# A change to a kernel

A Trainium2 kernel in raw Bass. Each change is traced through the code before it is run; then its result is given, and at the end why.

## The inputs

From the reference program:

~~~python
D_MODEL = 1024
BATCH = 1
SEQ = 256
DEPTH = 1
DEC_BATCH = 8
DEC_SEQ = 1
PAST_LEN = 2048
PAGE_SIZE = 128
CONV_DIM = D_MODEL
CONV_W = 3
HEAD_DIM = 64
N_HEADS = D_MODEL // HEAD_DIM
N_KV = max(N_HEADS // 8, 1)
GROUP = N_HEADS // N_KV
WINDOW = 128
ATTN_BLOCK = 128
ATTN_SCALE = HEAD_DIM ** -0.5
N_BUCKETS = 32
MAX_DISTANCE = 128
NEG_INF = -1e30
N_EXPERTS = 32
TOP_K = 4
D_EXPERT = D_MODEL
SWIGLU_ALPHA = 1.702
SWIGLU_LIMIT = 7.0
MOE_BLOCK = 128
EPS = 1e-5
IN_SPLITS = (CONV_DIM, CONV_DIM, CONV_DIM, N_HEADS * HEAD_DIM, N_KV * HEAD_DIM, N_KV * HEAD_DIM, D_MODEL, D_MODEL)
IN_DIM = sum(IN_SPLITS)
kernel_name = 'hybrid_shortconv_swa_moe_step'
_drawn_inputs = setup_inputs
def setup_inputs(seed: int = 0) -> dict:
    key = jax.random.key(seed)
    ks = jax.random.split(key, 24)
    def nrm(k, shape, s):
        return jax.random.normal(k, shape, jnp.float32) * s
    win_buf = min(WINDOW, PAST_LEN)
    return {
        'x_prompt': nrm(ks[0], (BATCH, SEQ, D_MODEL), 1.0),
        'x_sample': nrm(ks[1], (DEC_BATCH, DEC_SEQ, D_MODEL), 1.0),
        'state_conv': nrm(ks[2], (DEPTH, DEC_BATCH, CONV_W - 1, CONV_DIM), 1.0),
        'cache_k_win': nrm(ks[3], (DEPTH, DEC_BATCH, win_buf, N_KV, HEAD_DIM), 1.0),
        'cache_v_win': nrm(ks[4], (DEPTH, DEC_BATCH, win_buf, N_KV, HEAD_DIM), 1.0),
        'rel_bias': nrm(ks[5], (N_BUCKETS, N_HEADS), 0.5),
        'attn_norm_w': 1.0 + nrm(ks[6], (DEPTH, D_MODEL), 0.01),
        'w_in': nrm(ks[7], (DEPTH, D_MODEL, IN_DIM), D_MODEL ** -0.5),
        'conv_w': nrm(ks[8], (DEPTH, CONV_W, CONV_DIM), CONV_W ** -0.5),
        'q_norm_w': 1.0 + nrm(ks[9], (DEPTH, HEAD_DIM), 0.01),
        'k_norm_w': 1.0 + nrm(ks[10], (DEPTH, HEAD_DIM), 0.01),
        'sinks': nrm(ks[11], (DEPTH, N_HEADS), 0.5),
        'w_out': nrm(ks[12], (DEPTH, D_MODEL, D_MODEL), D_MODEL ** -0.5),
        'ffn_norm_w': 1.0 + nrm(ks[13], (DEPTH, D_MODEL), 0.01),
        'w_router': nrm(ks[14], (DEPTH, D_MODEL, N_EXPERTS), D_MODEL ** -0.5),
        'b_router': nrm(ks[15], (DEPTH, N_EXPERTS), 0.01),
        'w_up': nrm(ks[16], (DEPTH, N_EXPERTS, D_MODEL, 2 * D_EXPERT), D_MODEL ** -0.5),
        'b_up': nrm(ks[17], (DEPTH, N_EXPERTS, 2 * D_EXPERT), 0.01),
        'w_down': nrm(ks[18], (DEPTH, N_EXPERTS, D_EXPERT, D_MODEL), D_EXPERT ** -0.5),
        'b_down': nrm(ks[19], (DEPTH, N_EXPERTS, D_MODEL), 0.01),
    }
def setup_inputs(seed=0):
    import zlib
    import numpy as np
    out = dict(_drawn_inputs(seed))
    spreads = {}
    factors = {'q_norm_w': 8.0,
     'k_norm_w': 4.485,
     'sinks': 41.36,
     'b_up': 8.0,
     'b_down': 8.0,
     'b_router': 2.928}
    for name, (base, spread) in spreads.items():
        noise = np.random.default_rng([zlib.crc32(name.encode()), seed]).standard_normal(out[name].shape)
        drawn = base * np.exp(spread * noise) if base else spread * noise
        out[name] = __import__('jax').numpy.asarray(drawn.astype(out[name].dtype))
    for name, factor in factors.items():
        out[name] = (out[name] * factor).astype(out[name].dtype)
    return out
~~~

## The kernel

This version passes the check below. Parts that the changes do not touch are left out, as marked.

~~~python
from contextlib import ExitStack
import numpy as np
import concourse.bass as bass
from concourse import mybir
from concourse.alu_op_type import AluOpType as ALU
F32 = mybir.dt.float32
BF16 = mybir.dt.bfloat16
I32 = mybir.dt.int32
ACT = mybir.ActivationFunctionType
AX = mybir.AxisListType
D = 1024
SEQ, DEC = 256, 8
NT = SEQ + DEC
KT = D // 128
HD, NKV, GROUP = 64, 2, 8
NH = NKV * GROUP
WIN = 128
REV = 4 * WIN + 1
NBUCKET, MAXDIST = 32, 128
NE, TOPK = 32, 4
FF = 1024
EPS = 1e-5
NEG = -1e30
ALPHA, LIMIT = 1.702, 7.0
TOK = [(0, 128), (128, 128), (256, DEC)]
CAP = 64
PASSES = -(-NT // CAP)
PAIRS = NE // 2
SLOTS = 6
SLOT = 4096
W_IN_CHUNKS, W_OUT_CHUNKS = 13, 2
FIRST_CHUNKS = W_IN_CHUNKS + W_OUT_CHUNKS
ROWS = 4
UP_CHUNKS, DOWN_CHUNKS = 4, 2
PAIR_CHUNKS = UP_CHUNKS + DOWN_CHUNKS
SINGLE = {10: 0, 11: 1}
FIRST_PLACE = {0: 0, 1: 1, 2: 2, 3: 3, 4: 4, 5: 5, 6: 6, 7: 7, 8: 0, 9: 1}
FIRST_ORDER = [0, 1, 11, 2, 3, 10, 7, "8a", 4, "6a", 5, "6b", "refill"]
AHEAD = 7
FIRST_PIECES = [1, 1, 1, 1, 1, 1, 2, 2, 3, 3, 1, 1]
MOVED_BEFORE = {9: 1, 12: 2, 13: 3}
HALF_FREED = FIRST_CHUNKS + 1
FREED = {j: HALF_FREED + n + 1 for n, j in enumerate(FIRST_PLACE)}
UNIT = [1, 2, 3, 0]
UNITS_KEPT = len(UNIT)
ODD, EVEN = 0, -PAIR_CHUNKS
assert 2 * PAIR_CHUNKS % UNITS_KEPT == 0
PAIRS2_TURNS = 2 * PAIR_CHUNKS // UNITS_KEPT
# ... lines 49 to 56 stand in the diff
def filled(c):
    return sum(32 * (n > 0) for n in range(c + 1) if place(n) == place(c))
def before(c, what="w"):
    r = RING.index((what, c)) - SLOTS
    return RING[r][1] + 1 if r >= 0 else 0
def slot(c, s):
    return 100 * c + s
XIN, BG, CG, QC, KC_, VC_, GC, GA = 0, 1024, 2048, 3072, 4096, 4224, 4352, 5376
C_ID, C_IOTA, C_SEL, C_BLK, C_TRI, C_ONE, C_BUCKET, C_N = 0, 128, 193, 227, 355, 483, 611, 739
V_ANORM, V_FNORM, V_CONV, V_QN, V_KN, V_N = 0, 8, 16, 40, 41, 42
def constants():
    c = np.zeros((128, C_N), np.float32)
    p = np.arange(128)
    c[:, C_ID:C_ID + 128] = np.eye(128)
    c[:, C_BLK:C_BLK + 128] = (p[:, None] // HD) == (p[None, :] // HD)
    c[:, C_TRI:C_TRI + 128] = p[:, None] < p[None, :]
    c[:, C_ONE:C_ONE + 128] = 1.0
    c[:, C_IOTA:C_IOTA + CAP + 1] = np.arange(CAP + 1)
    rel = np.arange(128)
    exact = NBUCKET // 2
    far = exact + (np.log(np.maximum(rel, 1).astype(np.float32) / np.float32(exact))
                   / np.float32(np.log(MAXDIST / exact)) * np.float32(NBUCKET - exact)).astype(np.int32)
    bucket = np.where(rel < exact, rel, np.minimum(far, NBUCKET - 1))
    c[0:NBUCKET, C_BUCKET:C_BUCKET + 128] = bucket[None, :] == np.arange(NBUCKET)[:, None]
    c[:, C_SEL:C_SEL + NE + 2] = (p[:, None] % NE) == np.arange(NE + 2)[None, :] % NE
    return c
def tile_list():
    tiles = [("k", 0, 0, 0), ("v", 0, 1, 0)]
    groups = [("q", 0), ("q", 1), ("cg", 0), ("xin", 0), ("bg", 0), ("gc", 0),
              ("cg", 1), ("xin", 1), ("bg", 1), ("gc", 1), ("ga", 0), ("ga", 1)]
    for c, (kind, half) in enumerate(groups):
        tiles += [(kind, c + 1, j, 4 * half + j) for j in range(4)]
    return tiles
TILES = tile_list()
# ... lines 91 to 97 stand in the diff
SECOND_TURNS = (slot(7, 1), slot(9, 4))
SPLIT_STEPS = [slot(9, 6), slot(10, 1), slot(10, 4)]
# ... lines 100 to 110 stand in the diff
             9: (slot(8, 1), slot(8, 2), slot(8, 3), slot(8, 4)),
             10: (slot(9, 1), slot(9, 2), slot(9, 6), slot(10, 0)),
             11: (slot(10, 0), slot(10, 1), slot(10, 3), slot(10, 4)),
             12: (slot(11, 2), slot(11, 3), slot(12, 1), slot(12, 2))}
def moves(u):
    blocks = [(0, qi, kj) for qi in range(4) for kj in range(4) if qi + kj >= 3]
    if UNITS[u][0]:
        blocks += [(1, qi, kj) for qi in range(4) for kj in range(4) if qi + kj <= 3]
    return blocks
def prob_column(u, b, qi, kj):
    j = 4 * b + kj - 3 + qi if UNITS[u][0] else kj
    return slice(32 * j, 32 * j + 32)
def moves_of(u, queue):
    return (moves(u)[::2], moves(u)[1::2])[queue] if u else (moves(u), [])[queue]
MOVED, SYNC_MOVED = ([16 * sum(len(moves_of(v, q)) for v in range(u + 1)) for u in range(len(UNITS))] for q in range(2))
BIAS_MOVES = 12
SPLITS = 3
def plan():
    after = {n: [] for n in range(len(TILES))}
    after.update({slot(c, s): [] for c in SEVEN for s in range(7)})
    after[0].append(("rstd", 0))
# ... lines 132 to 138 stand in the diff
        after[j + 1].append(("square_in", j))
    after[3].append(("v_rows", 0))
# ... lines 141 to 147 stand in the diff
    for n, step in enumerate(SIDE_MOVES):
        after[step].append(("side_move", n))
    for t in range(KT):
        after[FIRST_TAP_STEPS[t]].append(("first_tap", t))
        after[TAP_STEPS[t]].append(("taps", t))
    for n, step in enumerate(STATE_TAP_STEPS):
        after[step].append(("state_taps", n))
    for c in SEVEN:
        for n, step in enumerate(SUM_STEPS[c]):
            after[step].append(("sums", (c, n)))
    for n in after:
        for what in ("turn", "scores", "bias", "peak", "exp", "norm", "values"):
            for u, at in enumerate(UNIT_STEPS):
                if at[("scores", "bias", "peak", "exp", "norm", "turn", "values").index(what)] == n:
                    after[n].append((what, u))
    for n, step in enumerate(SECOND_TURNS):
        after[step].append(("turn", len(UNITS) + 1 + n))
    after[CONV_STEP].append(("conv_rows", 0))
    for n in range(SPLITS):
        after[SPLIT_STEPS[n]].append(("split", n))
    assert not any(after[n] for n in range(len(TILES)) if TILES[n][1] in SEVEN)
    steps = [("anorm", 0), ("s_cols", 0)]
    for n in range(len(TILES)):
        c = TILES[n][1]
        if c not in SEVEN:
            steps.append(("tile", n))
            steps += after[n]
        elif TILES[n][2] == 0:
            for s in range(7):
                steps.append(("slot", (c, s)))
                steps += after[slot(c, s)]
    return steps
STEPS = plan()
V_TURNED, K_TURNED, CACHE_TURNED, QUERIES_MOVED, CONV_TURNED = 1, 2, 3, 4, 5
TURNS = [(0, 0), (1, 0), (0, 1), (1, 1)]
RAW_TILES = 2
COLS = [(2, 0, 8), (0, 0, 4), (0, 4, 4), (1, 0, 4), (1, 4, 2), (1, 6, 2)]
BRANCH = [("out", (2, 0)), ("out", (0, 0)), ("x_cols", 0), ("rms", 2), ("out", (0, 1)), ("x_cols", 1), ("logits", 2),
          ("s_split", 0), ("out", (1, 0)), ("x_cols", 2), ("rms", 0), ("part", (0, 0, 6)), ("groups", 0), ("x_cols", 3),
          ("logits", 0), ("part", (0, 6, KT)), ("half", 0), ("part", (1, 0, 4)), ("count", 0), ("part", (1, 4, 6)),
          ("x_cols", 4), ("part", (1, 6, KT)), ("half", 1), ("ahead", 1), ("x_cols", 5), ("rms", 1), ("logits", 1),
          ("gather", 1), ("count", 1), ("gather", 2)]
FILLS_OF = {"slot": 0, "sides": 0, "sums": 0, "half": 0, "tile": 0, "square_in": 0, "side_move": 0, "q_inverse": 0, "first_tap": 0, "taps": 0, "state_taps": 0, "split": 0, "qknorm": 0, "scores": 0, "bias": 0, "exp": 0, "norm": 0, "turn": 0, "peak": 0, "s_norm": 0, "s_exp": 0, "out": 0, "rms": 0,
            "v_rows": 0, "k_rows": 0, "state_cols": 0, "cache_cols": 0, "conv_rows": 0,
            "s_split": 0, "part": 0, "ahead": 0, "gather": 0, "s_scores": 2, "q_norm": 2}
FILL, _n = {}, 0
for _s in STEPS + BRANCH + [("x_turn", n) for n in range(4)]:
    _n += FILLS_OF.get(_s[0], 1)
    FILL[_s] = _n
PRE_FILLS = _n
PAIR_FILLS = 10
FIRST_FILLS, LAST_FILLS, REGATHER = 6, 7, 4
PAIR_BASE = PRE_FILLS + FIRST_FILLS - PAIR_FILLS
MAIN_FILLS = PRE_FILLS + FIRST_FILLS + PAIR_FILLS * (PAIRS - 2) + LAST_FILLS
OVER_BASE = MAIN_FILLS + REGATHER - PAIR_FILLS * PAIRS
OUTPUTS = [(0, 0), (1, 0), (0, 1), (1, 1)]
EARLY = {0: 2, 1: 2, 2: 2, 3: 2, 4: 2, 5: 4, 6: 2, 7: 2, 8: 2, 9: 2, 10: 2, 11: 2}
LAST_ROWS = {7: (2, 2), 8: (2, 2), 9: (2, 2), 10: (2, 2), 11: (2, 1, 1)}
HN_HALVES = [(0, 0), (1, 0), (0, 1), (1, 1)]
BY_ACT = ("cg", "gc", "ga")
TILE_FULL, DVE_TILES, ACT_TILES = {}, {}, {}
FULL, DVE_READ, ACT_DONE, GATED, GATED_BEFORE, UNITS_BEFORE = {}, {}, {}, {}, {}, {}
LAST = SEVEN[-1]
def counts():
    full = d = a = g = units = 0
    for what, n in STEPS:
        if what == "scores" and UNITS[n][0]:
            units = n + 1
        elif what == "tile":
            DVE_TILES[n], ACT_TILES[n] = d, a
            full += 1
            TILE_FULL[n] = full
            if TILES[n][0] in BY_ACT:
                a += 1
            else:
                d += 1
            g += TILES[n][0] in ("gc", "ga")
        elif what == "slot" and n[1] == 0:
            c = n[0]
            GATED_BEFORE[c] = g
            kind = TILES[2 + 4 * (c - 1)][0]
            gated = kind in ("gc", "ga")
            for s in range(7):
                full += 1
                FULL[c, s] = full
            for name in ("r1", "c11", "w", "c22", "c12", "c21"):
                if name != "c11" or kind in ("bg", "xin"):
                    d += 1
                    DVE_READ[c, name] = d
            for name in ("t1", "c11", "c22", "c12", "c21"):
                if name == "t1" or gated or name == "c11" and kind == "cg":
                    a += 1
                    ACT_DONE[c, name] = a
            for name in ("c22", "c12", "c11", "c21"):
                if gated:
                    g += 1
                    GATED[c, name] = g
        elif what == "slot" and n[1] == 4:
            UNITS_BEFORE[n[0]] = units
counts()
AFTER_XIN = [c for c in SEVEN if STEPS.index(("slot", (c, 0))) > STEPS.index(("sides", 4))]
def seven_before(u):
    chunks = [n[0] for what, n in STEPS[:STEPS.index(("scores", u))] if what == "slot" and n[1] == 6]
    return chunks[-1] if chunks and UNITS[u][0] else 0
after_seven = [seven_before(u) for u in range(len(UNITS))]
VECS = 4
class Count:
    def __init__(self, sem, base=0):
        self.sem, self.n = sem, base
    def next(self):
        self.n = self.n + 1
        return self.n
def build(nc, x_prompt, x_sample, state_conv, cache_k, cache_v, rel_bias, attn_norm_w, w_in, conv_w, q_norm_w,
          k_norm_w, sinks, w_out, ffn_norm_w, w_router, b_router, w_up, b_up, w_down, b_down, consts,
          y_prompt, y_sample, conv_prompt, k_prompt, v_prompt, conv_sample, k_sample, v_sample):
    with ExitStack() as ctx:
        def sb(name, shape, dt=F32):
            return ctx.enter_context(nc.sbuf_tensor(name, shape, dt))
        def sem(name):
            return ctx.enter_context(nc.semaphore(name))
        ring = sb("ring", [128, SLOTS, SLOT])
        x = sb("x", [128, 3, D])
        hn = sb("hn", [128, 3, D])
        cst = sb("cst", [128, C_N])
        rows = sb("rows", [128, 128])
        cols = sb("cols", [128, V_N])
        rb = sb("rb", [NBUCKET, NH])
        brouter = sb("brouter", [128, NE])
        fnorm = sb("fnorm", [128, KT])
        sink = sb("sink", [128, NKV, GROUP])
        conv_row = sb("conv_row", [128, D])
        state_c = sb("state_c", [128, KT, DEC, 2])
        keys = sb("keys", [128, 1024])
        v_row = keys[:, 0:384].rearrange("p (m f) -> p m f", m=3)
        kR = keys[:, 640:896]
        tmp = sb("tmp", [128, 2, NT])
        rt = sb("rt", [128, NT])
        stat = sb("stat", [128, 64])
        flag = sb("flag", [1, 4], I32)
        AREA = 8 * NT * 4 + KT * (NT + 2) + 2 * NT + 8 * sum(WIDTH) + 8 * WIDTH[1] + 2048 + KT * NT // 4
        area = sb("area", [128, AREA])
        class Area:
            def __init__(self, at):
                self.at = at
            def take(self, n):
                self.at += n
                assert self.at <= AREA
                return area[:, self.at - n:self.at]
        one = Area(0)
        hT = one.take(KT * NT).rearrange("p (k n) -> p k n", k=KT)
        yc = one.take(KT * NT).rearrange("p (k n) -> p k n", k=KT)
        ya = one.take(KT * NT).rearrange("p (k n) -> p k n", k=KT)
        cx = one.take(KT * (NT + 2)).rearrange("p (k n) -> p k n", k=KT)
        kT = one.take(NT)
        vT = one.take(NT)
        qT = one.take(KT * NT).rearrange("p (k n) -> p k n", k=KT)
        xw = qT
        rstd = tmp[:, 1, :]
        squares = [tmp[:, 0, :]] + 2 * [ya[:, 4 + n, :] for n in range(4)]
        q_rows = [cx[:, 6 + g, 2:] for g in range(2)]
        table = [one.take(8 * w).rearrange("p (h s) -> p h s", h=8) for w in WIDTH]
        prob = one.take(8 * WIDTH[1]).rearrange("p (h s) -> p h s", h=8)
        probT = one.take(2048).rearrange("p (b h q) -> p b h q", b=2, h=8)
        hn_flat = hn[:].rearrange("p m d -> p (m d)")
        k_cache = ya.rearrange("p k n -> p (k n)")[:, 0:1024].rearrange("p (b f) -> p b f", b=DEC)
        v_cache = hn_flat[:, 1024:2048].rearrange("p (b f) -> p b f", b=DEC)
        k_cacheT = hn_flat[:, 2048:3072].rearrange("p (b s) -> p b s", b=DEC)
        stab = sb("stab", [128, WIN])
        s_table = conv_row[:, 512:512 + NKV * (WIN + 1)].rearrange("p (kv s) -> p kv s", kv=NKV)
        s_q = conv_row[:, 772:836].rearrange("p (m r) -> p m r", m=2)
        s_prob = hn[:, 2, 0:512].rearrange("p (kv m s) -> p kv m s", kv=NKV, m=2)
        s_probT = hn[:, 2, 512:1024].rearrange("p (kv m r) -> p kv m r", kv=NKV, m=2)
        state_rows = conv_row[:, 0:KT * 32]
        state_blocks = conv_row[:, KT * 32:2 * KT * 32]
        vR = yc[:, 0, 0:SEQ]
# ... lines 323 to 334 left out
        BASE = 2 * KT * NT - SLOT
        at = [BASE + n * SLOT for n in range(4)]
        single = [area[:, at[2]:at[2] + SLOT], area[:, at[3]:at[3] + SLOT]]
# ... lines 338 to 341 left out
        two = Area(at[2])
# ... lines 343 to 354 left out
        assert two.at <= at[3]
        two.at = at[3]
# ... lines 357 to 360 left out
        assert two.at == at[3] + SLOT
# ... lines 362 to 369 left out
        def unit(u):
            if u < SLOTS // 2:
                return ring[:, 2 * u:2 * u + 2, :].rearrange("p a n -> p (a n)")
            return area[:, at[0]:at[0] + 2 * SLOT]
# ... lines 374 to 440 left out
        tile_free_dve = sem("tile_free_dve")
# ... lines 442 to 459 left out
        tap_ready = sem("tap_ready")
        quarters_made = sem("quarters_made")
# ... lines 462 to 589 left out
        def _(sp):
# ... lines 591 to 593 left out
            for n, (dst, src) in enumerate(w_in_chunk(0)):
# ... lines 595 to 599 left out
            for n, (dst, src) in enumerate(w_in_chunk(1)):
# ... lines 601 to 723 left out
            for b in range(PAIR_CHUNKS):
# ... lines 725 to 727 left out
                for h in range(2):
# ... lines 729 to 733 left out
                    for n, size in enumerate(LAST_ROWS[j]):
# ... lines 735 to 738 left out
            def store(fills):
                for k, (m, h) in enumerate(OUTPUTS):
# ... lines 741 to 771 left out
        def _(pool):
# ... lines 773 to 840 left out
            load_table(4)
            move_blocks(1)
            pool.wait_ge(misc_free, FILL["s_values", 0])
            for q in range(4):
                pool.dma_start(raw_up[32 * q:32 * q + 32], b_up[:, 512 * q:512 * q + 512]).then_inc(bias_loaded, 16)
                pool.dma_start(raw_down[32 * q:32 * q + 32], b_down[:, 256 * q:256 * q + 256]).then_inc(bias_loaded, 16)
            move_blocks(2)
            move_blocks(3)
            pool.wait_ge(blocks_turned, CONV_TURNED)
            for q in range(4):
                old, new = (conv_blocks[32 * q + a:32 * q + b].rearrange("p (t r) -> p t r", r=32) for a, b in ((22, 24), (24, 32)))
                pool.dma_start(conv_prompt[0, 0].rearrange("j (t q r) -> q j t r", q=4, r=32)[q], old).then_inc(stored, 16)
                pool.dma_start(conv_sample[0, :, 1, :].rearrange("b (t q r) -> q b t r", q=4, r=32)[q], new).then_inc(stored, 16)
            pool.wait_ge(misc_free, FILL["values", 3])
            pool.wait_ge(bias_cast, SPLITS)
            for c in range(3):
                rows_ = slice(32 * c, 32 * c + 32)
                for q in range(4):
                    part = slice(32 * q, 32 * q + 32)
                    pool.dma_start(bias_up[rows_, 512 * q:512 * q + 512], up_parts[part, c]).then_inc(bias_moved, 16)
                    pool.dma_start(bias_down[rows_, 256 * q:256 * q + 256], down_parts[c][part]).then_inc(bias_moved, 16)
            pool.wait_ge(stored, 16 * 11)
        @block.scalar
        def _(act):
            act.dma_start(x[:, 1, 0:512], x_prompt[0, 128:256, 0:512]).then_inc(x_loaded[1][0], 16)
            act.dma_start(ident, consts[:, C_ID:C_ID + 128]).then_inc(ident_loaded, 16)
            act.dma_start(rows[V_ANORM:V_ANORM + KT, :], attn_norm_w.rearrange("(k p) -> k p", p=128)).then_inc(anorm_loaded, 16)
            act.dma_start(x[:, 1, 512:D], x_prompt[0, 128:256, 512:D]).then_inc(x_loaded[1][1], 16)
            act.dma_start(rows[V_FNORM:V_FNORM + KT, :], ffn_norm_w.rearrange("(k p) -> k p", p=128)).then_inc(vecs_loaded, 16)
            act.dma_start(rows[V_CONV:V_CONV + 3 * KT, :], conv_w.rearrange("j (k p) -> (j k) p", p=128)).then_inc(vecs_loaded, 16)
            act.wait_ge(cleared, 1)
            nc.scalar.activation(stat[:, 63:64], stat[:, 62:63], ACT.Sqrt)
            act.wait_ge(x_loaded[1][0], 16)
            nc.scalar.activation(hn[:, 1, 0:512], x[:, 1, 0:512], ACT.Square, accum_out=stat[:, 1:2])
            act.wait_ge(x_sample_loaded, 16)
            nc.scalar.activation(hn[0:DEC, 2, :], x[0:DEC, 2, :], ACT.Square, accum_out=stat[0:DEC, 2:3])
            def raw_columns(h):
                act.wait_ge(x_halves, 2 * h + 2)
                for k in range(4):
                    o = 1024 + 512 * h + 128 * k
                    ins = nc.scalar.activation(xw[:, 4 * h + k, 128:256], pA[:, o:o + 128], ACT.Copy,
                                               scale=cols[:, V_ANORM + 4 * h + k:V_ANORM + 4 * h + k + 1])
                ins.then_inc(raw_act, 1)
            act.wait_ge(misc_free, FILL["anorm", 0])
            raw_columns(0)
            raw_columns(1)
            act.wait_ge(x_loaded[1][1], 16)
            nc.scalar.activation(hn[:, 1, 512:D], x[:, 1, 512:D], ACT.Square, accum_out=stat[:, 4:5]).then_inc(norm_sq, 1)
            act.wait_ge(norm_in, 1)
            nc.scalar.activation(stat[:, 8:11], stat[:, 8:11], ACT.Sqrt).then_inc(norm_rt, 1)
            act.dma_start(rev_sink, sinks.rearrange("(h a) -> h a", a=1)).then_inc(sink_col_loaded, 16)
            for kv in range(NKV):
                act.dma_start(sink[:, kv, :],
                              bass.AP(sinks.tensor, sinks.offset + kv * GROUP, [[0, 128], [1, GROUP]])).then_inc(sink_loaded, 16)
            sigs = 0
            for what, a in STEPS:
                if what == "square_in":
                    act.wait_ge(tile_free_dve, 1 if a == 0 else a + 2)
                    if a == 5:
                        act.wait_ge(misc_free, FILL["q_sum", 0])
                    src = kT if a == 0 else qT[:, a - 1, :]
                    nc.scalar.activation(squares[a], src, ACT.Square).then_inc(sq_ready, 1)
                elif what == "qknorm":
                    act.wait_ge(misc_free, FILL["square", 0])
                    nc.scalar.activation(squares[0], squares[0], ACT.Sqrt).then_inc(rt_out, 1)
                elif what == "q_sum":
                    act.wait_ge(misc_free, FILL["q_sum", a])
                    nc.scalar.activation(q_rows[a], q_rows[a], ACT.Sqrt).then_inc(rt_out, 1)
                elif what == "first_tap":
                    if a == 0:
                        act.wait_ge(v_moved, 16 * 16)
                        act.wait_ge(vnew_loaded, 16 * 4)
                        act.wait_ge(kv_stored, 16 * 16)
                    c = 4 if a < 4 else 8
                    if c in SEVEN:
                        act.wait_ge(quarters_made, 2 if a % 4 < 2 else 3)
                        act.wait_ge(tile_free_dve, DVE_READ[c, "c12"])
                    else:
                        act.wait_ge(tile_free_dve, DVE_TILES[TILES.index(("xin", c, a % 4, a))] + 1)
                    nc.scalar.activation(yc[:, a, 0:SEQ], cx[:, a, 0:SEQ], ACT.Copy,
                                         scale=cols[:, V_CONV + a:V_CONV + a + 1]).then_inc(tap_ready, 1)
                elif what == "side_move":
                    act.wait_ge(h_ready, KT + 4)
                    if a < 2:
                        act.wait_ge(scores_full, 2)
                        act.wait_ge(blocks_turned, QUERIES_MOVED)
                        nc.scalar.activation((side1, side2)[a], (early1, early2)[a], ACT.Copy).then_inc(sides_moved, 1)
                    else:
                        act.wait_ge(misc_free, FILL["s_values", 0])
                        nc.scalar.activation(in_pairs(side4), early4, ACT.Copy).then_inc(sides_moved, 1)
                elif what == "tile":
                    kind, _, _, t = TILES[a]
                    if kind == "cg":
                        act.wait_ge(tile_full, TILE_FULL[a])
                        nc.scalar.activation(cx[:, t, 2:], pB[:, a % 2, 0:NT], ACT.Copy).then_inc(tile_free_act, 1)
                    elif kind in ("gc", "ga"):
                        act.wait_ge(tile_full, TILE_FULL[a])
                        if sigs >= 2:
                            act.wait_ge(sig_used, sigs - 1)
                        else:
                            act.wait_ge(qk_normed, 1)
                        nc.scalar.activation(tmp[:, sigs % 2, :], pB[:, a % 2, 0:NT],
                                             ACT.Sigmoid).then_inc(tile_free_act, 1)
                        sigs += 1
                elif what == "slot":
                    c, s = a
                    gated = (c, "c22") in ACT_DONE
                    if s == 0:
                        act.wait_ge(tile_full, FULL[c, 0])
                        if c - 1 in SEVEN:
                            act.wait_ge(tile_free_dve, DVE_READ[c - 1, "w"])
                        elif GATED_BEFORE[c]:
                            act.wait_ge(sig_used, GATED_BEFORE[c])
                        else:
                            act.wait_ge(qk_normed, 1)
                        nc.scalar.activation(t1, pairs_of(bank_x), ACT.Copy).then_inc(tile_free_act, 1)
                    elif s == 2 and (c, "c11") in ACT_DONE and not gated:
                        act.wait_ge(tile_full, FULL[c, 2])
                        nc.scalar.activation(quarter(cx[:, :, 2:], c, "c11"), pairs_of(bank_x), ACT.Copy).then_inc(tile_free_act, 1)
                    elif s == 2 and gated:
                        act.wait_ge(tile_full, FULL[c, 2])
                        act.wait_ge(tile_free_dve, DVE_READ[c, "r1"])
                        if GATED_BEFORE[c]:
                            act.wait_ge(sig_used, GATED[c - 1, "c11"] if (c - 1, "c11") in GATED else GATED_BEFORE[c])
                        nc.scalar.activation(s_, pairs_of(bank_x), ACT.Sigmoid).then_inc(tile_free_act, 1)
                    elif s >= 4 and gated:
                        name, b = (("c22", c_), ("c12", w_), ("c21", r1))[s - 4]
                        act.wait_ge(tile_free_dve, DVE_READ[c, name])
                        nc.scalar.activation(b, b, ACT.Sigmoid).then_inc(tile_free_act, 1)
                elif what == "exp":
                    width = WIDTH[UNITS[a][0]]
                    act.wait_ge(prob_biased, a + 1)
                    for h in range(8):
                        nc.scalar.activation(prob[:, h, 0:width], prob[:, h, 0:width], ACT.Exp,
                                             bias=stat[:, 16 + h:17 + h], accum_out=stat[:, 24 + h:25 + h])
                    nc.scalar.activation(stat[:, 32:40], stat[:, 32:40], ACT.Exp).then_inc(exp_done, 1)
                elif what == "norm":
                    width = WIDTH[UNITS[a][0]]
                    act.wait_ge(inverse_ready, a + 1)
                    for h in range(8):
                        ins = nc.scalar.activation(prob[:, h, 0:width], prob[:, h, 0:width], ACT.Copy, scale=stat[:, 40 + h:41 + h])
                    ins.then_inc(prob_ready, 1)
                elif what == "split":
                    if a == 0:
                        act.wait_ge(bias_loaded, 16 * 8)
                        act.wait_ge(probT_ready, 3)
                    else:
                        act.wait_ge(bias_left, a)
                    nc.scalar.activation(up_parts[:, a], raw_up, ACT.Copy)
                    nc.scalar.activation(down_parts[a], raw_down, ACT.Copy).then_inc(bias_cast, 1)
                elif what == "s_exp":
# ... lines 992 to 1030 left out
            for n, a in enumerate((2, 0, 1)):
# ... lines 1032 to 1107 left out
            pair(1, "second")
            with act.Fori(2, PAIRS - 1) as i:
                pair(i, "steady")
            pair(PAIRS - 1, "whole")
            act.wait_ge(flag_ready, 1)
            over = act.value_load(flag[0:1, 0:1], min_val=0, max_val=1)
            with act.If(over > 0):
                with act.Fori(1, PASSES) as q:
                    with act.Fori(0, PAIRS) as i:
                        pair(q * PAIRS + i, "over")
        @block.vector
        def _(dve):
            V = nc.vector
            step = Count(dve_step)
            def link(ins):
                ins.then_inc(dve_step, 1)
                dve.wait_ge(dve_step, step.next())
            misc = Count(misc_full)
            def misc_bank():
                n = misc.next()
                dve.wait_ge(misc_full, n)
                return pM[:, (n - 1) % 2, :]
            V.memset(zeros, 0.0).then_inc(warm_ready, 1)
            V.memset(stat[:], 0.0)
            V.memset(state_rows, 0.0)
            V.memset(cx[:, :, 0:2], 0.0)
            for t in (lg, mask, t32, gate):
                V.memset(t[:], 0.0)
            link(V.memset(rev_sb, NEG))
            V.memset(flag_f32[:], 0.0).then_inc(cleared, 1)
            def columns(n):
                m, k0, nk = COLS[n]
                t0, r = TOK[m]
                src = misc_bank()[:, 0:nk * r].rearrange("p (k n) -> p k n", k=nk)
                return V.tensor_copy(x1_cols[:, k0:k0 + nk, :] if m == 1 else hT[:, k0:k0 + nk, t0:t0 + r], src)
            def weighted(k0, nk, t0, r, src):
                return V.tensor_tensor(xw[:, k0:k0 + nk, t0:t0 + r], src.rearrange("p (k n) -> p k n", k=nk),
                                       cols[:, V_ANORM + k0:V_ANORM + k0 + nk].unsqueeze(2).to_broadcast([128, nk, r]),
                                       ALU.mult)
            def squared(h):
                f = slice(512 * h, 512 * h + 512)
                dve.wait_ge(x_loaded[0][h], 16)
                return V.scalar_tensor_tensor(out=hn[:, 0, f], in0=x[:, 0, f], scalar=1.0, in1=x[:, 0, f],
                                              op0=ALU.mult, op1=ALU.mult, accum_out=stat[:, 3 * h:3 * h + 1])
            def finish(c, name):
                nonlocal freed
                kind = TILES[2 + 4 * (c - 1)][0]
                g = {"c11": s_, "c22": c_, "c12": w_, "c21": r1}[name]
                out = quarter(yc, c, name)
                dve.wait_ge(tile_free_act, ACT_DONE[c, name])
                if kind == "gc":
                    dve.wait_ge(tile_free_dve, DVE_READ[c, "r1"])
                    V.tensor_tensor(out, g, out, ALU.mult).then_inc(sig_used, 1)
                else:
                    dve.wait_ge(sig_used, freed)
                    dve.wait_ge(misc_free, misc.n)
                    link(V.tensor_tensor(g, g, quarter(ya, c, name), ALU.mult))
                    V.tensor_tensor(out, g, out, ALU.add).then_inc(sig_used, 1)
                freed += 1
                assert freed == GATED[c, name]
            def seven(c, s):
                gated = (c, "c22") in ACT_DONE
                plain = TILES[2 + 4 * (c - 1)][0] == "cg"
                def read(name, out, a, b):
                    V.tensor_tensor(out, a, pairs_of(b), ALU.add).then_inc(tile_free_dve, 1)
                def place_of(name, g):
                    return quarter(cx[:, :, 2:], c, name) if plain else g
                xin = TILES[2 + 4 * (c - 1)][0] == "xin"
                def times(name, g):
                    if plain:
                        return
                    dve.wait_ge(tile_free_dve, DVE_READ[c, name])
                    if xin:
                        out = quarter(cx[:, :, 2:], c, name)
                        V.tensor_tensor(out, g, out, ALU.mult).then_inc(quarters_made, 1)
                        dve.wait_ge(quarters_made, ("c22", "c12", "c21").index(name) + 1)
                    else:
                        out = quarter(yc, c, name)
                        link(V.tensor_tensor(out, g, out, ALU.mult))
                if s == 0:
                    if (c - 1, "c21") in GATED:
                        finish(c - 1, "c21")
                    return
                if s != 2 or not (gated or plain):
                    dve.wait_ge(tile_full, FULL[c, s])
                if s == 1:
                    dve.wait_ge(tile_free_act, ACT_DONE[c, "t1"])
                    if (c - 1, "c21") in GATED:
                        dve.wait_ge(sig_used, GATED[c - 1, "c21"])
                    elif c - 1 in SEVEN:
                        dve.wait_ge(tile_free_dve, DVE_READ[c - 1, "c21"])
                    read("r1", r1, t1, bank_y)
                elif s == 2 and not (gated or plain):
                    if xin:
                        dve.wait_ge(tile_free_act, ACT_DONE[c - 1, "c11"])
                        dve.wait_ge(tile_free_dve, DVE_READ[c - 1, "c21"])
                    out = quarter(cx[:, :, 2:] if xin else yc, c, "c11")
                    V.tensor_tensor(out, pairs_of(bank_x), out, ALU.mult).then_inc(tile_free_dve, 1)
                elif s == 3:
                    read("w", w_, t1, bank_y)
                elif s == 4:
                    dve.wait_ge(tile_free_dve, DVE_READ[c, "w"])
                    read("c22", place_of("c22", c_), w_, bank_u)
                    if not gated:
                        times("c22", c_)
                elif s == 5:
                    read("c12", place_of("c12", w_), w_, bank_v)
                    if gated:
                        finish(c, "c22")
                    else:
                        times("c12", w_)
                elif s == 6:
                    if gated:
                        finish(c, "c12")
                    read("c21", place_of("c21", r1), r1, bank_u)
                    if not gated:
                        times("c21", r1)
                    else:
                        finish(c, "c11")
                        if c == LAST:
                            finish(c, "c21")
            def add_weights(c, n):
                a11, a12, a21, a22 = weights(c)
                s1, s2, s3, s4 = weight_sums(c)
                done = 4 * SEVEN.index(c)
                if n == 0:
                    dve.wait_ge(*weights_loaded(c))
                    if before(c, "s"):
                        dve.wait_ge(ring_free, before(c, "s"))
                elif n == 1:
                    dve.wait_ge(sums_ready, done + 1)
                elif n == 3:
                    dve.wait_ge(sums_ready, done + 2)
                out, x0, x1, op = ((s1, a21, a22, ALU.add), (s2, s1, a11, ALU.subtract),
                                   (s3, a11, a21, ALU.subtract), (s4, a12, s2, ALU.subtract))[n]
                V.tensor_tensor(out, x0, x1, op).then_inc(sums_ready, 1)
            freed = 0
            for what, a in STEPS:
                if what == "slot":
                    seven(*a)
                elif what == "sums":
                    add_weights(*a)
                elif what == "sides":
                    if a in (1, 3):
                        dve.wait_ge(h_ready, KT + (1 if a == 1 else 2))
                    side, x0, x1 = ((early1, b12, b11), (early2, b22, early1), (side3[0], b22, b12),
                                    (early4, in_pairs(b21), in_pairs(early2)), (side3[1], b22, b12))[a]
                    V.tensor_tensor(side, x0, x1, ALU.subtract).then_inc(h_ready, 1)
                elif what == "anorm":
                    V.tensor_copy(cols[:, V_ANORM:V_ANORM + KT], misc_bank()[:, 0:KT]).then_inc(misc_free, 1)
                    dve.wait_ge(misc_free, FILL["anorm", 0])
# ... lines 1259 to 1280 left out
                elif what == "tile":
                    kind, c, j, t = TILES[a]
                    src = pB[:, a % 2, 0:NT]
                    if j == 0 and (c - 1, "c21") in GATED:
                        finish(c - 1, "c21")
# ... lines 1286 to 1427 left out
                elif what == "s_scores":
# ... lines 1429 to 1441 left out
                elif what == "s_norm":
# ... lines 1443 to 1448 left out
                elif what == "s_turn":
                    V.tensor_copy(s_probT.rearrange("p kv m r -> p (kv m r)"), misc_bank()).then_inc(misc_free, 1)
                elif what == "s_values":
# ... lines 1452 to 1602 left out
            for n, a in enumerate((2, 0, 1)):
# ... lines 1604 to 1784 left out
        def _(pe):
# ... lines 1786 to 1803 left out
            def product(c, s):
                a11, a12, a21, a22 = weights(c)
                s1, s2, s3, s4 = weight_sums(c)
                early = c in EARLY_SIDES
# ... lines 1808 to 1811 left out
                opening = c - 1 not in SEVEN
# ... lines 1813 to 1821 left out
                elif s == 1:
                    pe.wait_ge(sums_ready, 4 * SEVEN.index(c) + 2)
# ... lines 1824 to 1835 left out
                elif s == 4:
                    pe.wait_ge(sums_ready, 4 * SEVEN.index(c) + 3)
# ... lines 1838 to 1840 left out
                    if not opening:
                        pe.wait_ge(tile_free_dve, DVE_READ[c - 1, "c21"])
                elif s == 5:
                    pe.wait_ge(sums_ready, 4 * SEVEN.index(c) + 4)
                    if not opening:
                        pe.wait_ge(tile_free_dve, DVE_READ[c - 1, "c12"])
                elif s == 6:
# ... lines 1848 to 1851 left out
                    pe.wait_ge(tile_free_dve, DVE_READ[c, "c22"])
# ... lines 1853 to 1864 left out
            for what, a in STEPS:
# ... lines 1866 to 1879 left out
                elif what == "rstd":
                    b = misc_bank()
                    pe.wait_ge(norm_inv, 1)
                    for m, (t0, r) in enumerate(TOK):
# ... lines 1884 to 1891 left out
                elif what == "tile":
# ... lines 1893 to 1897 left out
                    if j < 2 and c - 1 in SEVEN:
# ... lines 1899 to 1936 left out
                elif what == "slot":
# ... lines 1938 to 1960 left out
                elif what == "scores":
# ... lines 1962 to 1966 left out
                    if after_seven[a]:
                        pe.wait_ge(tile_free_dve, DVE_READ[after_seven[a], "c21"])
# ... lines 1969 to 1993 left out
                elif what == "s_scores":
# ... lines 1995 to 2003 left out
                elif what == "s_turn":
# ... lines 2005 to 2009 left out
                elif what == "s_values":
# ... lines 2011 to 2022 left out
            def out_part(a, n, k0, k1):
# ... lines 2024 to 2026 left out
                for k in range(k0, k1):
                    if a == n == 0 and k == KT - 2:
                        pe.wait_ge(sig_used, GATED[LAST, "c21"])
# ... lines 2030 to 2056 left out
            for what, a in BRANCH:
                if what == "out":
# ... lines 2059 to 2061 left out
                    if a == 2:
                        for ch in (W_IN_CHUNKS, W_IN_CHUNKS + 1):
                            pe.wait_ge(ring_full[place(ch)], filled(ch))
                        for k0 in (0, 4):
                            pe.wait_ge(sig_used, GATED[LAST, "c12"] if k0 else GATED[LAST - 1, "c21"])
# ... lines 2067 to 2183 left out
            def pair(g, pairs2, odd, kind, halves=False, pair1=False, pair2=False, left_over=None):
# ... lines 2185 to 2296 left out
                def gate_turn(b, freed=False):
                    pe.wait_ge(gpick_ready, g + 1)
                    for m, (t0, r) in enumerate(TOK):
# ... lines 2300 to 2324 left out
                def own_scatters(k):
                    for n, (m, h) in enumerate(OUTPUTS):
# ... lines 2327 to 2492 left out
def kernel(**inputs):
# ... lines 2494 to 2504 left out
    for n, shape in enumerate(_OUTS):
# ... lines 2506 to 2509 left out
~~~

## The check

Each version is built for the chip and then run in the instruction-level simulator with its race detector on. The run must end, and the outputs must be finite and agree with the reference within bounds. A version can fail by a data race, a semaphore race, a deadlock, NaN or inf, wrong values, a read of memory that it has not written, or a refusal by the build. The simulator fills memory that was never written with NaN and refuses most reads of bytes that still belong to an earlier tile.

## Change 1, to the kernel above

~~~diff
--- before.py
+++ after.py
@@ -49,8 +49,8 @@
 HALF_PAIRS = (1, 2)
 PAIR1_FREED = HALF_FREED + len(FIRST_PLACE)
 LOOP_FREED = PAIR1_FREED + 2 * PAIR_CHUNKS - PAIR_CHUNKS
-SEVEN = (3, 5, 6, 7, 8, 9, 10, 11, 12)
-EARLY_SIDES = (3, 5)
+SEVEN = (3, 4, 5, 6, 7, 8, 9, 10, 11, 12)
+EARLY_SIDES = (3, 4, 5)
 RING = [(what, c) for c in range(FIRST_CHUNKS) for what in (("w", "s") if c in SEVEN else ("w",))]
 def place(c, what="w"):
     return (RING.index((what, c)) - len(RING)) % SLOTS
@@ -91,7 +91,7 @@
 CHUNK_COL = {"q": QC, "cg": CG, "xin": XIN, "bg": BG, "gc": GC, "ga": GA}
 UNITS = [(0, 0), (1, 0), (1, 4), (0, 4)]
 WIDTH = [WIN, WIN + 32]
-UNIT_STEPS = [(slot(3, 2), slot(3, 4), slot(3, 4), slot(3, 6), slot(3, 6), slot(5, 4), slot(5, 6)),
+UNIT_STEPS = [(slot(3, 2), slot(3, 4), slot(3, 4), slot(4, 0), slot(4, 2), slot(5, 4), slot(5, 6)),
               (slot(5, 0), slot(5, 1), slot(5, 2), slot(5, 3), slot(5, 4), slot(7, 0), slot(7, 3)),
               (slot(7, 0), slot(7, 0), slot(7, 2), slot(7, 3), slot(8, 0), slot(9, 4), slot(9, 6)),
               (slot(9, 3), slot(9, 5), slot(9, 6), slot(10, 0), slot(10, 2), slot(11, 1), slot(11, 3))]
@@ -100,11 +100,12 @@
 CONV_STEP = slot(10, 2)
 SIDE_STEPS = [5, 6, 7, 8, slot(9, 0)]
 STATE_TAP_STEPS = [6, slot(7, 4)]
-FIRST_TAP_STEPS = [15, 16, 17, 17, slot(8, 5), slot(8, 5), slot(8, 6), slot(8, 6)]
-TAP_STEPS = [16, 17, slot(5, 0), slot(5, 0), slot(8, 6), slot(8, 6), slot(9, 1), slot(9, 1)]
+FIRST_TAP_STEPS = [slot(4, 5), slot(4, 5), slot(4, 6), slot(4, 6), slot(8, 5), slot(8, 5), slot(8, 6), slot(8, 6)]
+TAP_STEPS = [slot(4, 6), slot(4, 6), slot(5, 1), slot(5, 1), slot(8, 6), slot(8, 6), slot(9, 1), slot(9, 1)]
 SIDE_MOVES = [slot(5, 2), slot(5, 4), slot(6, 0)]
 SUM_STEPS = {3: (7, 8, 9, slot(3, 0)),
-             5: (slot(3, 1), slot(3, 2), slot(3, 6), 14),
+             4: (slot(3, 1), slot(3, 2), slot(3, 4), slot(3, 6)),
+             5: (slot(4, 0), slot(4, 1), slot(4, 4), slot(5, 2)),
              6: (slot(5, 3), slot(5, 5), slot(6, 0), slot(6, 1)),
              7: (slot(6, 4), slot(6, 6), slot(7, 2), slot(7, 3)),
              8: (slot(7, 4), slot(7, 5), slot(7, 6), slot(8, 0)),
@@ -132,7 +133,7 @@
     after[1].append(("vectors", 0))
     after[0].append(("square_in", 0))
     after[2] += [("square", 0), ("qknorm", 0), ("bias_table", 0)]
-    for g, at in enumerate(((6, 7, 8, 9), (slot(3, 1), slot(3, 3), slot(3, 5), 14))):
+    for g, at in enumerate(((6, 7, 8, 9), (slot(3, 1), slot(3, 3), slot(3, 5), slot(4, 1)))):
         for n, what in enumerate((("q_sum", g), ("q_inverse", g), ("q_norm", (g, 0)), ("q_norm", (g, 1)))):
             after[at[n]].append(what)
     for j in range(1, 9):
@@ -141,7 +142,7 @@
     after[5].append(("k_rows", 0))
     after[5].append(("state_cols", 0))
     after[7].append(("cache_cols", 0))
-    for n, what in ((15, "s_scores"), (16, "s_exp"), (17, "s_norm"), (slot(5, 3), "s_turn"), (slot(5, 5), "s_values")):
+    for n, what in ((slot(4, 2), "s_scores"), (slot(4, 4), "s_exp"), (slot(4, 6), "s_norm"), (slot(5, 3), "s_turn"), (slot(5, 5), "s_values")):
         after[n].append((what, 0))
     for n, step in enumerate(SIDE_STEPS):
         after[step].append(("sides", n))
~~~

### Trace

1. The diff, in order.
 - `SEVEN` and `EARLY_SIDES` gain chunk 4 (xin, half 0). Four plain tiles 14 to 17 become seven slots. This touches `RING`, `FULL`, `DVE_READ`, `ACT_DONE`, `quarters_made`, and the cx quarters.
 - `UNIT_STEPS[0]`: exp and norm of unit 0 move from slot(3,6) to slot(4,0) and slot(4,2).
 - `FIRST_TAP_STEPS` and `TAP_STEPS`: taps 0 to 3 move onto slots of chunks 4 and 5. This touches cx, yc, `tap_ready`.
 - `SUM_STEPS`: a row for 4 is added and the row for 5 moves later. This touches `sums_ready`, `ring_free`.
 - The second q_norm of group 1 moves from step 14 to slot(4,1).
 - s_scores, s_exp and s_norm move from steps 15, 16, 17 to slots (4,2), (4,4), (4,6).

2. Do all steps still exist in `plan()`? Tiles 14 to 17 belong to chunk 4, which is now in SEVEN, and the assert demands that nothing hangs on them. The moved entries all use slot(4,·), slot(3,·) or slot(5,·), and `after.update` makes those keys for every c in SEVEN. `SIDE_STEPS` and `STATE_TAP_STEPS` use 5 to 8 and slots. Nothing is left on 14 to 17, so the assert holds.

3. Ring. RING grows from 24 to 25 entries: w0, w1, w2, w3, s3, w4, s4, w5, s5, w6, s6, w7, s7, and so on. Does any load or sum wait for a chunk freed later than itself?
 - s4 has index 6, so r=0 (w0) and the wait is 1.
 - w5 has index 7, r=1, wait 2. s5: r=2, wait 3.
 - w6: r=3 (w3), wait 4. s6: r=4 (s3), wait 4.
 - w7: r=5 (w4), wait 5.
 Each is an earlier chunk, so there is no cycle here. `place` counts from the end of RING, so chunks 5 and up keep their places; w0 to w4 shift by one. Lines using the ring early are left out.

4. Sums. `done = 4 * SEVEN.index(c)` gives 0 for c=3, 4 for c=4, 8 for c=5. The order on VectorE is c=3 at 7, 8, 9, (3,0); c=4 at (3,1), (3,2), (3,4), (3,6); c=5 at (4,0), (4,1), (4,4), (5,2). These are monotone. TensorE at s=1 of chunk 5 wants 8+2=10, reached after slot(4,1); at s=5 it wants 12, reached after slot(5,2). No wait is unreachable.

5. Chunk 4 itself on VectorE and ScalarE. At s=0 the t1 copy waits `DVE_READ[3, "w"]`. At s=2, xin waits `ACT_DONE[c - 1, "c11"]`, which exists since chunk 3 is cg, and `DVE_READ[3, "c21"]`, so every quarter that cg wrote into cx is complete before it is multiplied. At s=1, r1 waits for `DVE_READ[3, "c21"]`. `counts()` gives chunk 4 six VectorE reads and one ScalarE read (t1), matching `read` and the s=2 product. This closes.

6. `quarters_made` in chunk 4. `times` does `V.tensor_tensor(out, g, out, ALU.mult).then_inc(quarters_made, 1)` and then waits for index+1. The products c22, c12, c21 bring the count to 1, 2, 3. `first_tap` 0 and 1 at slot(4,5) wait for `2`, and 2 and 3 at slot(4,6) wait for `3`. Those values are exact for this chunk. Taps 0 and 1 follow at slot(4,6) and taps 2 and 3 at slot(5,1), after their first_tap on `tap_ready`; the tap body is left out.

7. `quarters_made` in chunk 8, the other xin chunk. Before the change, chunk 8 was the only xin chunk in SEVEN, so its counts were also 1, 2, 3. Now chunk 4 has already left the count at 3, and chunk 8 takes it to 4, 5, 6. Does any printed line add a base for the second chunk? The writer's wait is `("c22", "c12", "c21").index(name) + 1`, giving 1, 2, 3. The reader's is `act.wait_ge(quarters_made, 2 if a % 4 < 2 else 3)` for a = 4 to 7 as well. Neither has an offset, and no printed line clears the semaphore. All of chunk 8's waits on it are met before chunk 8 begins.

8. Does another wait cover chunk 8's first taps? The only other one is `act.wait_ge(tile_free_dve, DVE_READ[c, "c12"])`. That increment sits on `read("c12", place_of("c12", w_), w_, bank_v)`; for xin, `place_of` returns w_, so at that moment the cx quarter c12 is not multiplied yet. The product `times("c12", w_)`, which writes cx, is issued afterwards. ScalarE at slot(8,5) then copies `cx[:, a, 0:SEQ]` for a=4, 5 while VectorE may be writing that quarter.

9. The case a=6, 7 at slot(8,6) is wider. ScalarE needs only the same `DVE_READ[8, "c12"]`, while `read("c21", ...)` and `times("c21", r1)` come two VectorE operations later, behind `tile_full`. For xin, ScalarE takes part only at s=0 (t1), so between slots (8,5) and (8,6) its stream holds no other wait. The four quarters tile the half's features and tokens, so whichever features c12 and c21 hold, a first tap of half 1 reads bytes whose multiply has no ordering edge. The Trainium skill's architecture page says the engines run in parallel and meet only through semaphores, so stream position gives nothing.

10. The same vacuous waits on VectorE itself. `dve.wait_ge(quarters_made, ...)` was a same-engine fence between the product and later VectorE readers of cx (the taps at slot(8,6) and slot(9,1)). The VectorE page states that program order alone does not make a same-engine read-after-write safe. This may be a second weakness from the same cause, unless another wait covers these readers; the taps' own lines are left out.

11. Remaining places.
 - `seven_before(1)` for scores at slot(5,1) now gives chunk 4, and `DVE_READ[4, "c21"]` exists.
 - `opening` turns false for chunk 5, whose predecessor's reads exist too.
 - Unit 0's norm at slot(4,2) still precedes its turn at slot(5,4).
 - FILL follows STEPS, so misc bank numbers track the moved steps.
 - Early sides are moved only at slot(5,2) and later, after chunk 4 has begun using them; the lines choosing the sides are left out.

12. Weighing. Nothing printed shows a cycle or a refusal, and chunk 4 is ordered. The fault is in chunk 8: a stale count of 3 satisfies the waits for 2 and 3, leaving ScalarE's reads of cx for a=4 to 7 unordered with VectorE's multiplies. All increments come from one in-order engine and are monotone, so the lost edge shows as two unordered accesses to the same SBUF bytes rather than as a contest between increments. Wrong values could follow, but the race detector would meet the access pair first. The forecast is a data race on cx around slots (8,5) and (8,6).

Verdict before the run: it fails with a data race (chance of passing: 4 in 100).

### Result

The version failed with a data race.

~~~text
RaceCondition: Single-core race (core 0)
READ(area) without proper synchronization with prior op WRITE(area) which is DVE instruction #202, but this READ is only synchronized with DVE instructions through #201.
Prior Instruction I-1626 : DVE TensorTensor wait:S[tile_free_dve]>=42 out=[dt.float32@area_set+7534:[[17264, 128], [266, 2], [1, 132]]] in=[dt.float32@rt_set:[[264, 128], [1, 264]], dt.float32@area_set+7534:[[17264, 128], [266, 2], [1, 132]]] op=AluOpType.mult  update:S[quarters_made]++1
Current Instruction I-909 : ACT Activation wait:S[tile_free_dve]>=42 out=[dt.float32@area_set+3168:[[17264, 128], [1, 256]]] in=[dt.float32@area_set+7400:[[17264, 128], [1, 256]], 0, dt.float32@cols_set+20:[[42, 128], [1, 1]], 0] func=ActivationFunctionType.Copy  update:S[tap_ready]++1
~~~

## Trying a fix

Steps 7 and 8 found it. I-909 copies cx row 4 (7400) into yc, so it is first_tap 4; I-1626 is chunk 8's c12 product, at 7534. Both wait only for `tile_free_dve` 42, `DVE_READ[8, "c12"]`. The reader needs base 3 for chunk 8; the writer's wait gets it too.

~~~diff
--- before.py
+++ after.py
@@ -52,4 +52,5 @@
 SEVEN = (3, 4, 5, 6, 7, 8, 9, 10, 11, 12)
 EARLY_SIDES = (3, 4, 5)
+XIN_SEVEN = [c for c in (4, 8) if c in SEVEN]
 RING = [(what, c) for c in range(FIRST_CHUNKS) for what in (("w", "s") if c in SEVEN else ("w",))]
 def place(c, what="w"):
@@ -915,5 +916,5 @@
                     c = 4 if a < 4 else 8
                     if c in SEVEN:
-                        act.wait_ge(quarters_made, 2 if a % 4 < 2 else 3)
+                        act.wait_ge(quarters_made, 3 * XIN_SEVEN.index(c) + (2 if a % 4 < 2 else 3))
                         act.wait_ge(tile_free_dve, DVE_READ[c, "c12"])
                     else:
@@ -1182,5 +1183,5 @@
                         out = quarter(cx[:, :, 2:], c, name)
                         V.tensor_tensor(out, g, out, ALU.mult).then_inc(quarters_made, 1)
-                        dve.wait_ge(quarters_made, ("c22", "c12", "c21").index(name) + 1)
+                        dve.wait_ge(quarters_made, 3 * XIN_SEVEN.index(c) + ("c22", "c12", "c21").index(name) + 1)
                     else:
                         out = quarter(yc, c, name)
~~~

Chunk 4 keeps counts 1 to 3 and chunk 8 now waits for 4 to 6, so the first taps 4 and 5 follow the c12 product and 6 and 7 follow c21. The total is exactly 6, and each product is issued before its tap, so no cycle appears. The remaining risk is a second fault in left-out lines, such as the taps or ring loads; the run had already reached chunk 8, which makes that less likely. Chance of passing: 82 in 100.

The patched version passed the check.

The run confirms that the base of 3 orders chunk 8's first taps after its products; nothing was run on a chip. It is a cure: chunk 4's waits keep their values, and no overlap or part of the change is given up. The VectorE hunk was not tested alone, so its need is not proven. "Both wait only for `tile_free_dve` 42" is false for ScalarE, which also waits for `quarters_made` 2, already met.

## Why change 1 failed

The rule that decides the case comes from the code and the message: on a semaphore that is never cleared or lowered, an absolute count that is to prove a later chunk's own increments must include the total that the earlier chunks left.

Before the change chunk 8 was the only chunk that incremented `quarters_made`, so 2 meant c22 and c12 done and 3 meant c21 done as well.

A chip could be harmed too: the Trainium skill's architecture page says that the engines run in parallel and meet only through semaphores.

The trace in hindsight. Step 7 decided it, and step 8 named the exact pair.
Step 9 is false in "come two VectorE operations later": after `read("c12", ...)` come the c12 product, the c21 add and the c21 product, so that last one is third.
Step 11 is false in "scores at slot(5,1)": the first entry of `UNIT_STEPS[1]` is slot(5,0); chunk 4 still precedes it.
Step 10's doubt about VectorE's own fence: the patched version adds the base `3 * XIN_SEVEN.index(c)` to its wait, but `times("c21", r1)` also waits for `DVE_READ[8, "c21"]`, behind the c22 and c12 products; no message shows that VectorE's stale wait left anything unordered.
Steps 3, 6, 10 and 11 touch left-out lines; the patched version's pass settles the doubts of steps 3, 6 and 11 for the simulator.

To carry over. When a change lets a second chunk run code that increments a semaphore counted from zero, recount each absolute wait on that semaphore for the later chunk, on the producing engine as well as the consuming one.
